# A change to a kernel

A Trainium2 kernel in raw Bass. Each change is traced through the code before it is run; then its result is given, and at the end why.

## The inputs

From the reference program:

~~~python
D_MODEL = 1024
BATCH = 1
SEQ = 512
DEPTH = 2
CHUNK = 64
N_MIXERS = 4
MIX_WIDTH = D_MODEL
GROUP_WIDTH = MIX_WIDTH // N_MIXERS
N_HEADS = 4
HEAD_DIM = GROUP_WIDTH // N_HEADS
CONV_WIDTH = 4
GDN_DK = HEAD_DIM
GDN_DV = HEAD_DIM
DIFF_DH = HEAD_DIM // 2
DIFF_DV = HEAD_DIM
Q_BLOCK = 128
REL_BUCKETS = 32
REL_MAX_DIST = 128
RG_C = 8.0
RG_BLOCKS = N_HEADS
RG_BLOCK_W = GROUP_WIDTH // RG_BLOCKS
GLA_DK = HEAD_DIM // 2
GLA_DV = HEAD_DIM
GLA_RANK = 16
GLA_TAU = 16.0
D_FF = 2816
N_EXPERTS = 8
TOP_K = 2
D_FF_EXPERT = 3584
MOE_BLOCK = 128
N_DENSE = (DEPTH + 1) // 2
N_MOE = DEPTH // 2
EPS = 1e-6
SPLIT_SIZES = (
    N_HEADS * GDN_DK, N_HEADS * GDN_DK, N_HEADS * GDN_DV, N_HEADS * GDN_DV, N_HEADS, N_HEADS,
    N_HEADS * 2 * DIFF_DH, N_HEADS * 2 * DIFF_DH, N_HEADS * DIFF_DV,
    GROUP_WIDTH, GROUP_WIDTH,
    N_HEADS * GLA_DK, N_HEADS * GLA_DK, N_HEADS * GLA_DV, N_HEADS * GLA_DV, GLA_RANK,
)
D_IN = sum(SPLIT_SIZES)
f32 = jnp.float32
~~~

The reference program's inputs, by name, type and shape:

~~~text
x: float32 [1, 512, 1024]
norm_mix: float32 [2, 1024]
w_in: float32 [2, 1024, 3096]
a_conv: float32 [2, 4, 768]
a_A_log: float32 [2, 4]
a_dt_bias: float32 [2, 4]
a_norm: float32 [2, 64]
b_lambda: float32 [2, 4, 32]
b_norm: float32 [2, 64]
rel_bias: float32 [32, 4]
c_conv_w: float32 [2, 4, 256]
c_conv_b: float32 [2, 256]
c_w_a: float32 [2, 4, 64, 64]
c_b_a: float32 [2, 256]
c_w_x: float32 [2, 4, 64, 64]
c_b_x: float32 [2, 256]
c_a_param: float32 [2, 256]
d_w_lr: float32 [2, 16, 128]
d_b_lr: float32 [2, 128]
d_norm: float32 [2, 64]
w_out: float32 [2, 1024, 1024]
norm_ffn: float32 [2, 1024]
ffn_w_gate: float32 [1, 1024, 2816]
ffn_w_up: float32 [1, 1024, 2816]
ffn_w_down: float32 [1, 2816, 1024]
moe_router: float32 [1, 1024, 8]
moe_w_gate: float32 [1, 8, 1024, 3584]
moe_w_up: float32 [1, 8, 1024, 3584]
moe_w_down: float32 [1, 8, 3584, 1024]
norm_final: float32 [1024]
~~~

## The kernel

This version passes the check below. Parts that the changes do not touch are left out, as marked.

~~~python
import math
from contextlib import ExitStack
import numpy as np
import concourse.bass as bass
from concourse import mybir
from concourse.alu_op_type import AluOpType as ALU
F32 = mybir.dt.float32
I32 = mybir.dt.int32
ACT = mybir.ActivationFunctionType
AX = mybir.AxisListType
P = 128
T = 512
NT = T // P
D = 1024
KD = D // P
L = 2
H = 4
HD = 64
CH = 64
NC = T // CH
# ... lines 21 to 24 left out
NE = 8
# ... lines 26 to 49 left out
TILES = [["xc0", "xc1", "gc0", "gc1"], ["sm", "qd", "kd", "rd0"], ["rd1", "k0", "k1", "q0"], "vv",
         ["q1", "v0", "v1", "ga0"], ["ga1", "qb0", "qb1", "kb0"], ["kb1"]]
CONV_A = ["k0", "k1", "q0", "q1", "v0", "v1"]
# ... lines 53 to 97 left out
        self.next = 0
        self.uses = {}
    def take(self, *keys):
        for k in keys:
            b = self.next % NBANK
            self.next += 1
            self.count[b] += 1
            self.uses[k] = (b, self.count[b])
# ... lines 106 to 112 left out
def build(nc, a, out, debug=None):
# ... lines 114 to 116 left out
    def sb(name, shape, dt=F32):
        return ctx.enter_context(nc.sbuf_tensor(name, shape, dt))
    sems = {}
    def sem(name):
        if name not in sems:
            sems[name] = ctx.enter_context(nc.semaphore(name))
        return sems[name]
    def of_layer(l, name, n):
        return PER_LAYER[name] * l + n
# ... lines 126 to 135 left out
    bias = sb("bias", [P, H, T])
# ... lines 137 to 139 left out
    X = sb("X", [P, NT, D])
# ... lines 141 to 146 stand in the diff
        return cst[:, o:o + w]
# ... lines 148 to 150 left out
    def m(off, n, width=512):
        v = M[:, off:off + n * width]
        return v.rearrange("p (n w) -> p n w", n=n) if n > 1 else v
    ident = C("ident")
    TMP = 0
# ... lines 156 to 161 stand in the diff
    sm = m(13824, 1)
    ggc = m(14336, 2)
    PAD = m(15360, 8, 516)
    pads = {n: i for i, n in enumerate(["xc0", "xc1"] + CONV_A)}
    def pad(n):
        return PAD[:, pads[n], 3:515]
# ... lines 168 to 185 left out
    eG = [slot0[:, 4, :], slot0[:, 5, :]]
    kbT = [slot0[:, 6, :], slot0[:, 7, :]]
    wT = slot0[:, 0:2, :]
    vn = slot0[:, 2:4, :].rearrange("p a w -> p (a w)").rearrange("p (t w) -> p t w", t=4)
    uu = slot0[:, 6:8, :].rearrange("p a w -> p (a w)").rearrange("p (t w) -> p t w", t=4)
    kbg = [m(0, 1), m(512, 1)]
    tok_kd, tok_kbg, tok_vb = m(1024, 4, 256), m(2048, 4, 256), m(3072, 4, 256)
    LT = [m(4096, 1), m(4608, 1)]
    Ps = [m(5120, 1), m(5632, 1)]
    rn = m(6144, 1)
# ... lines 196 to 204 stand in the diff
    sgb = m(7168, 2)
# ... lines 206 to 222 left out
    mx = small[:, 76:84].rearrange("p (t c) -> p t c", c=2)
    nmx = small[:, 84:92].rearrange("p (t c) -> p t c", c=2)
# ... lines 225 to 236 left out
    bk = Banks()
    bk.take(("bias", 0), ("bias", 1))
    ffn_place, ffn_per = bk.loop([(g, w) for g in range(2)
                                  for w in ["g0", "u0", "g1", "u1"] + [f"y{i}" for i in range(8)]])
# ... lines 241 to 254 stand in the diff
        bk.take(*[("tr", l, w, p) for w in ("kbg", "kd", "vb") for p in range(2)])
        for n in range(LEVELS):
            for t in range(NT + 1):
                if t < NT:
                    bk.take(("p", l, n, t))
                if n and t:
                    if n < LEVELS - 1:
# ... lines 262 to 281 stand in the diff
            ffn_base = list(bk.count)
# ... lines 283 to 292 left out
    GT = FTE // 4
    exp_per = [p + GT * g + e for p, g, e in zip(pro_per, grp_per, epi_per)]
    def use(key):
        return bk.uses[key]
# ... lines 297 to 299 left out
    def moe_use(turn, key, part, trip=None):
# ... lines 301 to 308 left out
    def claim(pe, u):
        b, n = u
        if not isinstance(n, int) or n > 1:
            pe.wait_ge(bank_free[b], n - 1)
        return ps[b]
    def filled(eng, u):
        eng.wait_ge(bank_full[u[0]], u[1])
        return ps[u[0]]
# ... lines 317 to 323 stand in the diff
    GU0 = FT // 4
# ... lines 325 to 341 left out
    def _(sp):
# ... lines 343 to 355 left out
        for h in range(H):
            src = bass.AP(tensor=toep.tensor, offset=h * P * 640 + 127, ap=[[639, P], [1, T]])
            sp.dma_start(bias[:, h, :], src).then_inc(sem("bias_in"), 16)
        for l in range(L):
# ... lines 360 to 362 left out
            for n, slot in enumerate(w_slots):
                if l == 0 and n == 0:
                    continue
# ... lines 366 to 378 stand in the diff
                    sp.dma_start(RING[:, slot, :], a["w_out"][l, n - 7]).then_inc(w_full[slot], 16)
# ... lines 380 to 436 left out
            sp.dma_start(a[name], ap({"MIX": MIX, "X": X, "HT": HT, "M": M, "small": small})).then_inc(sem("dumped"), 16)
# ... lines 438 to 440 left out
    def _(pe):
        mm = nc.tensor.matmul
        def done(ins, u):
            ins.then_inc(bank_full[u[0]], 1)
# ... lines 445 to 454 left out
        def setup():
            pe.wait_ge(sem("consts_in"), 16)
            pe.wait_ge(sem("rel_in"), 32)
# ... lines 458 to 484 stand in the diff
                for p in range(2):
                    pe.wait_ge(sem("conv_c"), of_layer(l, "conv_c", p + 1))
                    u = use(("rg", l, p, w))
                    done(mm(claim(pe, u)[:], gate_w[:, l, 2 * g + p, :], xcv[p], start=True, stop=True), u)
        def head_sums(l, who):
# ... lines 490 to 501 stand in the diff
# ... lines 502 to 504 left out
            for h in range(H):
# ... lines 506 to 508 left out
                for i in range(NT):
# ... lines 510 to 515 stand in the diff
            for k in range(4):
# ... lines 517 to 519 left out
                for i in range(2):
                    t = 2 * (k // 2) + i
# ... lines 522 to 527 stand in the diff
                u = use(("di", l, p))
# ... lines 529 to 536 left out
            pe.wait_ge(sem("d_state"), of_layer(l, "d_state", NC))
            for p in range(2):
                u = use(("dn", l, p))
                bank = claim(pe, u)
                for c in range(NC):
# ... lines 542 to 548 stand in the diff
# ... lines 549 to 619 left out
        def gdn_scan(l):
# ... lines 621 to 634 left out
            for k in range(2):
                u = use(("u", l, k))
                bank = claim(pe, u)
                for i in range(2):
                    for h in range(H):
                        ins = mm(bank[:, 256 * i + HD * h:256 * i + HD * h + HD], TT[:, 2 * k + i, h * P:(h + 1) * P],
                                 tok_vb[:, 2 * k + i, HD * h:HD * h + HD], start=True, stop=True)
# ... lines 642 to 664 stand in the diff
# ... lines 665 to 674 left out
            for p in range(2):
                u = use(("an", l, p))
                bank = claim(pe, u)
                for c in range(NC):
# ... lines 679 to 720 stand in the diff
            pe.wait_ge(w_full[1], 16 * (3 * l + 3))
            pe.wait_ge(w_full[2], 16 * (3 * l + 3))
# ... lines 723 to 871 left out
# ... lines 872 to 882 stand in the diff
# ... lines 883 to 891 left out
    def _(act):
        fn = nc.scalar.activation
        step = link(act, "act")
        def free(ins, u):
            ins.then_inc(bank_free[u[0]], 1)
# ... lines 897 to 899 left out
        def norm(l, w):
# ... lines 901 to 911 left out
            for d in range(0, KD, 2):
                u = use(("nT", l, w, d))
                free(fn(HT[:, d, :], filled(act, u)[:], ACT.Identity,
                        scale=pcol(l, "g_mix" if w == "m" else "g_ffn", d)), u)
        def setup():
# ... lines 917 to 921 left out
            step(fn(su[:, 4:8], su[:, 0:4], ACT.Exp, scale=-1.0))
# ... lines 923 to 942 stand in the diff
        def rglru(l):
            for w, dst in (("a", rga), ("x", rgx)):
                for p in range(2):
                    u = use(("rg", l, p, w))
                    free(fn(dst[p], filled(act, u)[:], ACT.Sigmoid, bias=pcol(l, "c_b" + w, p)), u)
            for p in range(2):
                act.wait_ge(sem("rg_loga"), of_layer(l, "rg_loga", p + 1))
                fn(rlt[p], rga[p], ACT.Tanh).then_inc(sem("rg_t"), 1)
            for p in range(2):
                fn(rla[p], rga[p], ACT.Exp, scale=-1.0).then_inc(sem("rg_a"), 1)
            for p in range(2):
                act.wait_ge(sem("rg_a"), of_layer(l, "rg_a", p + 1))
                act.wait_ge(sem("rg_t"), of_layer(l, "rg_t", p + 1))
                step(fn(rga[p], rlt[p], ACT.Ln, bias=1.0))
                fn(rga[p], rga[p], ACT.Exp, scale=-1.0).then_inc(sem("rg_r"), 1)
            for p in range(2):
                act.wait_ge(sem("rg_w"), of_layer(l, "rg_w", p + 1))
                fn(rlt[p], rlt[p], ACT.Sqrt).then_inc(sem("rg_q"), 1)
        def square(l, who, src, dst):
            for p in range(2):
                act.wait_ge(sem(f"raw_{who}"), of_layer(l, f"raw_{who}", p + 1))
                fn(dst[p], src[p], ACT.Square).then_inc(sem(f"sq_{who}"), 1)
            for p in range(2):
                u = use(("hs", l, who, p))
# ... lines 967 to 973 stand in the diff
            step(fn(zl, zb, ACT.Abs))
            step(fn(zl, zl, ACT.Exp, scale=-1.0))
            fn(zl, zl, ACT.Ln, bias=1.0).then_inc(sem("d_ln"), 1)
            act.wait_ge(sem("d_dec"), of_layer(l, "d_dec", 1))
            fn(de1, dD1, ACT.Exp, scale=1.0 / 16).then_inc(sem("d_exp"), 1)
            fn(de2, dD1, ACT.Exp, scale=-1.0 / 16).then_inc(sem("d_exp"), 1)
# ... lines 980 to 991 stand in the diff
            for k in range(4):
                act.wait_ge(sem("silu_a"), of_layer(l, "silu_a", k + 1))
                fn(SQ[:, k, :], pad(CONV_A[k]), ACT.Square).then_inc(sem("sq_kq"), 1)
            fn(BG[0:4, :], sm[0:4, :], ACT.Sigmoid).then_inc(sem("beta"), 1)
# ... lines 996 to 1025 left out
        def gdn_scan(l):
            for p in range(2):
                u = use(("w", l, p))
                free(fn(wT[:, p, :], filled(act, u)[:], ACT.Copy), u)
# ... lines 1030 to 1040 stand in the diff
                    w = (i + 1) * P
                    for c in range(2):
# ... lines 1043 to 1059 stand in the diff
            ins = fn(sgb[:, f, :], filled(act, ug)[:], ACT.Silu)
# ... lines 1061 to 1079 left out
        def experts():
# ... lines 1081 to 1108 left out
            for i in range(NT):
                fn(junk, X[:, i, :], ACT.Square, accum_out=ssq[:, i:i + 1]).then_inc(sem("ssq_end"), 1)
# ... lines 1111 to 1113 left out
        setup()
# ... lines 1115 to 1125 stand in the diff
            norm(l, "f")
# ... lines 1127 to 1136 left out
        nc.gpsimd.memset(PAD[:, :, 0:3], 0.0).then_inc(sem("pads"), 1)
        pool.wait_ge(sem("bias_in"), 16 * H)
        nc.gpsimd.memset(bias[0:CH, :, T - CH:T], NEG).then_inc(sem("bias_ready"), 1)
# ... lines 1140 to 1163 left out
    def _(dve):
        v = nc.vector
        step = link(dve, "dve")
        def free(ins, u):
            ins.then_inc(bank_free[u[0]], 1)
# ... lines 1169 to 1207 left out
        def conv(l, src, weights, j, dst, b=None, ready=None):
# ... lines 1209 to 1212 left out
            for k in range(1, 4):
                ins = v.scalar_tensor_tensor(dst, s[:, k:k + 512], w[k], dst, ALU.mult, ALU.add)
                if k < 3:
# ... lines 1216 to 1222 stand in the diff
            free(v.tensor_scalar(qd, filled(dve, u)[:], 32.0 ** -0.5, None, ALU.mult), u)
            u = use(("pj", l, "kd"))
            free(v.tensor_copy(kd, filled(dve, u)[:]), u)
            if l == 0:
                dve.wait_ge(sem("pads"), 1)
# ... lines 1228 to 1239 stand in the diff
                if k < 2:
                    free(v.tensor_scalar(qkb[:, k, :], src[:], 32.0 ** -0.5, None, ALU.mult), u)
                else:
                    free(v.tensor_copy(qkb[:, k, :], src[:]), u)
        def rglru(l):
            for p in range(2):
                evacuated(dve, use(("rg", l, p, "a")))
                v.tensor_scalar(rga[p], rga[p], sp8[:, l, p:p + 1], None, ALU.mult).then_inc(sem("rg_loga"), 1)
            for p in range(2):
                evacuated(dve, use(("rg", l, p, "x")))
                step(v.tensor_tensor(rgx[p], rgx[p], xcv[p], ALU.mult))
                dve.wait_ge(sem("rg_r"), of_layer(l, "rg_r", p + 1))
                v.scalar_tensor_tensor(rlt[p], rlt[p], 2.0, rga[p], ALU.mult, ALU.mult).then_inc(sem("rg_w"), 1)
            for p in range(2):
                dve.wait_ge(sem("rg_q"), of_layer(l, "rg_q", p + 1))
                step(v.tensor_tensor(rgx[p], rgx[p], rlt[p], ALU.mult))
                dve.wait_ge(sem("rg_a"), of_layer(l, "rg_a", p + 1))
                step(v.tensor_tensor_scan(rga[p], rla[p], rgx[p], 0.0, ALU.mult, ALU.add))
                evacuated(dve, use(("pj", l, f"gc{p}")))
                v.tensor_tensor(MIX[:, 4 + p, :], rga[p], ggc[:, p, :], ALU.mult).then_inc(sem("mix"), 1)
        def head_norm(l, who, base, g, gatebuf, const=None):
# ... lines 1261 to 1267 stand in the diff
                    ins = v.scalar_tensor_tensor(o, o, pcol(l, g), gatebuf[:, p, :], ALU.mult, ALU.mult)
# ... lines 1269 to 1272 left out
        def chunks(ap):
# ... lines 1274 to 1280 stand in the diff
            dve.wait_ge(sem("d_ln"), of_layer(l, "d_ln", 1))
            step(v.scalar_tensor_tensor(dD1, zb, 0.0, zl, ALU.min, ALU.subtract))
            step(v.tensor_tensor_scan(dG, C("scanmask"), dD1, 0.0, ALU.mult, ALU.add))
            v.tensor_tensor(chunks(dD1), chunks(dG), at_token(dG, CH // 2), ALU.subtract).then_inc(sem("d_dec"), 1)
            v.tensor_tensor(chunks(dD2), at_token(dG, CH - 1), chunks(dG), ALU.subtract).then_inc(sem("d_dec"), 1)
            dve.wait_ge(sem("d_exp"), of_layer(l, "d_exp", 1))
            v.tensor_tensor(de1, de1, qd, ALU.mult).then_inc(sem("d_prod"), 1)
            dve.wait_ge(sem("d_exp"), of_layer(l, "d_exp", 2))
            v.tensor_tensor(de2, de2, kd, ALU.mult).then_inc(sem("d_prod"), 1)
            dve.wait_ge(sem("d_exp"), of_layer(l, "d_exp", 3))
# ... lines 1291 to 1302 stand in the diff
                    u = use(("du", l, 2 * half + c))
# ... lines 1304 to 1307 left out
                for k in range(4):
# ... lines 1309 to 1312 left out
                    v.scalar_tensor_tensor(dS[:, n + 1, :], dS[:, n, :], chunks(deG)[:, n, CH - 1:CH],
                                           um[k % 2][:, 256 * (k // 2):256 * (k // 2) + 256], ALU.mult,
# ... lines 1315 to 1320 stand in the diff
                evacuated(dve, use(("di", l, p)))
                free(v.tensor_tensor(MIX[:, 6 + p, :], MIX[:, 6 + p, :], bank[:], ALU.add), u)
# ... lines 1323 to 1328 stand in the diff
                x = pad(CONV_A[k])
                v.scalar_tensor_tensor(x, x, 1.0 if k < 2 else HD ** -0.5, SQ[:, k, :], ALU.mult, ALU.mult).then_inc(sem("kq_n"), 1)
            r = slice(32, 36)
            v.tensor_scalar(gt1[r, :], sm[r, :], pcol(l, "a_dt", 0, 32, 36), None, ALU.add).then_inc(sem("a_zb"), 1)
# ... lines 1333 to 1354 left out
                dve.wait_ge(sem("silu_a"), of_layer(l, "silu_a", 5 + p))
# ... lines 1356 to 1371 left out
            for n in range(LEVELS):
                for t in range(NT):
# ... lines 1374 to 1382 left out
                    for w, dst in (("q", Tm), ("qt", TT)):
# ... lines 1384 to 1390 left out
# ... lines 1391 to 1417 stand in the diff
                evacuated(dve, use(("ai", l, p)))
# ... lines 1419 to 1446 stand in the diff
            r = slice(HD * (h % 2), HD * (h % 2) + HD)
            free(v.tensor_copy(MIX[r, 2 + h // 2, :], filled(dve, u)[r, :]), u)
            if h % 2:
                evacuated(dve, u)
                evacuated(dve, use(("ob", l, h - 1)))
                dve.sem_inc(sem("raw_b"), 1)
        def combine(l, n):
            s = n % 2
            w = (n % NT + 1) * P
            dve.wait_ge(sem("prob"), of_layer(l, "prob", 2 * n + 2))
            step(v.reciprocal(rr[:, s, :], rs[:, s, :]))
            step(v.tensor_tensor(rr[:, s, 1:2], rr[:, s, 1:2], nlam[:, l:l + 1], ALU.mult))
            step(v.tensor_scalar(sc[:, 2 * s + 1, 0:w], sc[:, 2 * s + 1, 0:w], rr[:, s, 1:2], None, ALU.mult))
            if n >= 2:
                filled(dve, use(("at", l, (n - 2) // NT, (n - 2) % NT)))
            v.scalar_tensor_tensor(at[:, s, 0:w], sc[:, 2 * s, 0:w], rr[:, s, 0:1], sc[:, 2 * s + 1, 0:w],
                                   ALU.mult, ALU.add).then_inc(sem("attn"), 1)
            dve.wait_ge(sem("attn"), of_layer(l, "attn", n + 1))
# ... lines 1465 to 1590 left out
# ... lines 1591 to 1601 stand in the diff
# ... lines 1602 to 1663 left out
        def tiles(x):
            x = x.reshape(x.shape[:-2] + (KD, P, n, P))
            lead = tuple(range(x.ndim - 4))
            return x.transpose(lead + tuple(len(lead) + k for k in (2, 1, 0, 3)))
# ... lines 1668 to 1672 left out
        "w_in": tiled.reshape(L, len(TILES), P, 4096), "gate_w": gw,
# ... lines 1674 to 1690 left out
~~~

## The check

Each version is built for the chip and then run in the instruction-level simulator with its race detector on. The run must end, and the outputs must be finite and agree with the reference within bounds. A version can fail by a data race, a semaphore race, a deadlock, NaN or inf, wrong values, a read of memory that it has not written, or a refusal by the build. The simulator fills memory that was never written with NaN and refuses most reads of bytes that still belong to an earlier tile.

## Change 1, to the kernel above

~~~diff
--- before.py
+++ after.py
@@ -141,6 +141,7 @@
     HT = sb("HT", [P, KD, T])
     MIX = sb("MIX", [P, KD, T])
     RING = sb("RING", [P, 3, 4096])
+    kb_w = sb("kb_w", [P, KD * P])[:]
     M = sb("M", [P, 19488])
     def C(name):
         o, w = COFF[name]
@@ -156,6 +157,7 @@
     qd, kd = m(6656, 1), m(7168, 1)
     srd = m(7680, 2)
     SQ = m(6656, 4)
+    squares = {"d": [SQ[:, 0, :], SQ[:, 1, :]], "b": [SQ[:, 0, :], SQ[:, 1, :]], "a": [SQ[:, 2, :], SQ[:, 3, :]]}
     vv = m(8704, 4)
     sga = m(10752, 2)
     qkb = m(11776, 4)
@@ -196,9 +198,9 @@
     aS = m(6656, 8, 256)
     BG = pad("xc0")
     gt1, gt2 = pad("xc1"), ggc[:, 0, :]
-    sc = m(0, 4)
-    at = m(2048, 2)
-    aT = [m(3072, 4), ]
+    at = m(0, 2)
+    sc = m(2048, 4)
+    aT = m(4096, 4)
     XN = m(0, 4, 1024)
     junk = m(4096, 1, 1024)
     actb = m(5120, 4)
@@ -241,14 +243,19 @@
     ffn_base = None
     for l in range(L):
         bk.take(*[("nT", l, "m", d) for d in range(KD)])
-        for names in TILES:
-            if names == "vv":
-                bk.take(*[("vv", l, i) for i in range(NT)])
-            else:
-                bk.take(*[("pj", l, n) for n in names])
+        pj = lambda *names: bk.take(*[("pj", l, n) for n in names])
+        pj("xc0", "xc1", "gc0", "gc1", "sm", "qd", "kd", "rd0", "rd1", "k0", "k1", "q0")
         bk.take(*[("rg", l, p, w) for w in "ax" for p in range(2)])
-        bk.take(("z", l), ("dk", l), *[("da", l, h) for h in range(H)], *[("du", l, c) for c in range(4)])
-        bk.take(*[("di", l, p) for p in range(2)], *[("dn", l, p) for p in range(2)], ("hs", l, "d", 0), ("hs", l, "d", 1))
+        bk.take(*[("vv", l, i) for i in range(NT)], ("z", l))
+        pj("q1", "v0")
+        bk.take(("dk", l), *[("da", l, h) for h in range(H)])
+        pj("v1", "ga0")
+        bk.take(*[("du", l, c) for c in range(4)])
+        pj("ga1", "qb0")
+        bk.take(*[("di", l, p) for p in range(2)], *[("dn", l, p) for p in range(2)])
+        pj("qb1", "kb0")
+        bk.take(("hs", l, "d", 0), ("hs", l, "d", 1))
+        pj("kb1")
         bk.take(*[("ss", l, t) for t in range(4)], ("gc", l), *[("gb", l, h) for h in range(H)])
         bk.take(*[("gp", l, p) for p in range(2)], *[("bb", l, p) for p in range(2)])
         bk.take(*[("kk", l, h) for h in range(H)], *[("qk", l, h) for h in range(H)])
@@ -262,20 +269,20 @@
                         bk.take(("q", l, n, t - 1))
                     bk.take(("qt", l, n, t - 1))
         bk.take(("w", l, 0), ("w", l, 1), ("u", l, 0), ("u", l, 1))
-        for c in range(NC):
-            bk.take(("ws", l, c))
-            if c < NC - 1:
-                bk.take(("up", l, c))
-        bk.take(("ai", l, 0), ("ai", l, 1), ("an", l, 0), ("an", l, 1), ("hs", l, "a", 0), ("hs", l, "a", 1))
-        for h in range(H):
-            for i in range(NT):
-                bk.take(("s", l, h, i, 0), ("s", l, h, i, 1))
-                if (h, i) != (0, 0):
-                    bk.take(("at", l) + ((h, i - 1) if i else (h - 1, NT - 1)))
-                if i == 0 and h:
-                    bk.take(("ob", l, h - 1))
+        for n in range(H * NT):
+            if n % 2 == 0:
+                bk.take(("ws", l, n // 2))
+            elif n // 2 < NC - 1:
+                bk.take(("up", l, n // 2))
+            bk.take(("s", l, n // NT, n % NT, 0), ("s", l, n // NT, n % NT, 1))
+            if n > 1:
+                bk.take(("at", l, (n - 2) // NT, (n - 2) % NT))
+            if n > NT and n % NT == 1:
+                bk.take(("ob", l, n // NT - 1))
+        bk.take(("at", l, H - 1, NT - 2))
+        bk.take(("ai", l, 0), ("ai", l, 1), ("an", l, 0), ("an", l, 1))
         bk.take(("at", l, H - 1, NT - 1), ("ob", l, H - 1))
-        bk.take(("hs", l, "b", 0), ("hs", l, "b", 1))
+        bk.take(("hs", l, "a", 0), ("hs", l, "a", 1), ("hs", l, "b", 0), ("hs", l, "b", 1))
         bk.take(*[("wo", l, i, n) for i in range(NT) for n in range(2)])
         bk.take(*[("nT", l, "f", d) for d in range(KD)])
         if l == 0:
@@ -317,7 +324,8 @@
     def evacuated(eng, u):
         eng.wait_ge(bank_free[u[0]], u[1])
     w_full = [sem(f"w_full{s}") for s in range(3)]
-    w_slots = [0, 1, 2, 0, 1, 2, 0, 1, 2]
+    w_slots = [0, 1, 2, 0, 1, 2, None, 1, 2]
+    w_per = [2, 3, 3]
     w_last = lambda l: [("pj", l, t[-1]) if t != "vv" else ("vv", l, NT - 1) for t in TILES]
     gu_full = [sem(f"gu_full{j}") for j in range(4)]
     d_full = [sem(f"d_full{j}") for j in range(2)]
@@ -366,13 +374,16 @@
                 if n < 3:
                     if l:
                         sp.wait_ge(bank_full[use(("f", "y7"))[0]], use(("f", "y7"))[1])
+                elif n == 6:
+                    if l:
+                        filled(sp, use(("pj", l - 1, "kb1")))
                 elif n < 7:
                     sp.wait_ge(bank_full[use(w_last(l)[n - 3])[0]], use(w_last(l)[n - 3])[1])
                 else:
                     u = use(w_last(l)[n - 3])
                     sp.wait_ge(bank_full[u[0]], u[1])
                 if n == 6:
-                    sp.dma_start(RING[:, slot, 0:1024], a["w_in"][l, n, :, 0:1024]).then_inc(w_full[slot], 16)
+                    sp.dma_start(kb_w, a["w_in"][l, n, :, 0:1024]).then_inc(sem("kb_w_full"), 16)
                 elif n < 7:
                     sp.dma_start(RING[:, slot, :], a["w_in"][l, n]).then_inc(w_full[slot], 16)
                 else:
@@ -458,27 +469,31 @@
             for k, (lo, n) in enumerate([(0, 320), (320, 320)]):
                 u = use(("bias", k))
                 done(mm(claim(pe, u)[0:4, 0:n], M[0:32, 640:644], M[0:32, lo:lo + n], start=True, stop=True), u)
-        def project(l):
-            base = 3 * l
-            for n, names in enumerate(TILES):
+        def tiles(l, *names):
+            for name in names:
+                n = next(n for n, load in enumerate(TILES) if name in load)
                 slot = w_slots[n]
-                pe.wait_ge(w_full[slot], 16 * (base + n // 3 + 1))
-                if names == "vv":
-                    w = RING[:, slot, :].rearrange("p (k c) -> p k c", k=KD)
-                    for i in range(NT):
-                        u = use(("vv", l, i))
-                        bank = claim(pe, u)
-                        for k in range(KD):
-                            ins = mm(bank[:], HT[:, k, i * P:(i + 1) * P], w[:, k, :], start=(k == 0), stop=(k == KD - 1))
-                        done(ins, u)
-                    continue
-                w = RING[:, slot, :].rearrange("p (t k c) -> p t k c", t=4, k=KD)
-                for t, name in enumerate(names):
-                    u = use(("pj", l, name))
-                    bank = claim(pe, u)
-                    for k in range(KD):
-                        ins = mm(bank[:], w[:, t, k, :], HT[:, k, :], start=(k == 0), stop=(k == KD - 1))
-                    done(ins, u)
+                if n == 6:
+                    pe.wait_ge(sem("kb_w_full"), 16 * (l + 1))
+                    w = kb_w[:, None, :].rearrange("p t (k c) -> p t k c", k=KD)
+                else:
+                    pe.wait_ge(w_full[slot], 16 * (w_per[slot] * l + n // 3 + 1))
+                    w = RING[:, slot, :].rearrange("p (t k c) -> p t k c", t=4, k=KD)
+                t = TILES[n].index(name)
+                u = use(("pj", l, name))
+                bank = claim(pe, u)
+                for k in range(KD):
+                    ins = mm(bank[:], w[:, t, k, :], HT[:, k, :], start=(k == 0), stop=(k == KD - 1))
+                done(ins, u)
+        def values(l):
+            pe.wait_ge(w_full[0], 16 * (w_per[0] * l + 2))
+            w = RING[:, 0, :].rearrange("p (k c) -> p k c", k=KD)
+            for i in range(NT):
+                u = use(("vv", l, i))
+                bank = claim(pe, u)
+                for k in range(KD):
+                    ins = mm(bank[:], HT[:, k, i * P:(i + 1) * P], w[:, k, :], start=(k == 0), stop=(k == KD - 1))
+                done(ins, u)
         def rglru(l):
             pe.wait_ge(sem("gw_in"), 48)
             for g, w in enumerate("ax"):
@@ -490,12 +505,12 @@
             for p in range(2):
                 pe.wait_ge(sem(f"sq_{who}"), of_layer(l, f"sq_{who}", p + 1))
                 u = use(("hs", l, who, p))
-                done(mm(claim(pe, u)[:], C("onesblk"), SQ[:, p, :] if who != "a" else LTP[p], start=True, stop=True), u)
-        LTP = [LT[0], LT[1]]
-        def gla(l):
+                done(mm(claim(pe, u)[:], C("onesblk"), squares[who][p], start=True, stop=True), u)
+        def gla_decay(l):
             evacuated(pe, use(("pj", l, "sm")))
             u = use(("z", l))
             done(mm(claim(pe, u)[:], wlr[64:80, l, :], sm[64:80, :], start=True, stop=True), u)
+        def gla_scores(l):
             pe.wait_ge(sem("d_prod"), of_layer(l, "d_prod", 4))
             u = use(("dk", l))
             bank = claim(pe, u)
@@ -510,6 +525,7 @@
                     c = slice(i * P, (i + 1) * P)
                     ins = mm(bank[:, c], de2[r, c], de1[r, c], start=True, stop=True)
                 done(ins, u)
+        def gla_updates(l):
             evacuated(pe, use(("dk", l)))
             for i in range(NT):
                 evacuated(pe, use(("vv", l, i)))
@@ -522,6 +538,7 @@
                     ins = mm(bank[:, 256 * i:256 * i + 256], dkt[r, t * P:(t + 1) * P], vv[r, t, 256:512],
                              start=True, stop=True)
                 done(ins, u)
+        def gla_out(l):
             for h in range(H):
                 evacuated(pe, use(("da", l, h)))
             for p in range(2):
@@ -542,7 +559,20 @@
                     ins = mm(bank[:, c * CH:(c + 1) * CH], dS[:, c, P * p:P * p + P], dqg[:, c * CH:(c + 1) * CH],
                              start=True, stop=True)
                 done(ins, u)
+        def project(l):
+            tiles(l, "xc0", "xc1", "gc0", "gc1", "sm", "qd", "kd", "rd0", "rd1", "k0", "k1", "q0")
+            rglru(l)
+            values(l)
+            gla_decay(l)
+            tiles(l, "q1", "v0")
+            gla_scores(l)
+            tiles(l, "v1", "ga0")
+            gla_updates(l)
+            tiles(l, "ga1", "qb0")
+            gla_out(l)
+            tiles(l, "qb1", "kb0")
             head_sums(l, "d")
+            tiles(l, "kb1")
         def gdn(l):
             for n in range(4):
                 pe.wait_ge(sem("sq_kq"), of_layer(l, "sq_kq", n + 1))
@@ -642,23 +672,25 @@
                 done(ins, u)
             evacuated(pe, use(("w", l, 0)))
             evacuated(pe, use(("w", l, 1)))
-            for c in range(NC):
-                t, o = c // 2, CH * (c % 2)
-                pe.wait_ge(sem("a_state"), of_layer(l, "a_state", c + 1))
-                u = use(("ws", l, c))
-                bank = claim(pe, u)
-                for p in range(2):
-                    ins = mm(bank[o:o + CH, p * P:(p + 1) * P], wT[:, p, c * CH:(c + 1) * CH],
-                             aS[:, c, p * P:(p + 1) * P], start=True, stop=True)
-                done(ins, u)
-                if c < NC - 1:
-                    evacuated(pe, use(("ws", l, c)))
-                    u = use(("up", l, c))
-                    bank = claim(pe, u)
-                    for p in range(2):
-                        ins = mm(bank[:, p * P:(p + 1) * P], tok_kd[o:o + CH, t, p * P:(p + 1) * P],
-                                 vn[o:o + CH, t, p * P:(p + 1) * P], start=True, stop=True)
-                    done(ins, u)
+        def scan_out(l, c):
+            o = CH * (c % 2)
+            pe.wait_ge(sem("a_state"), of_layer(l, "a_state", c + 1))
+            u = use(("ws", l, c))
+            bank = claim(pe, u)
+            for p in range(2):
+                ins = mm(bank[o:o + CH, p * P:(p + 1) * P], wT[:, p, c * CH:(c + 1) * CH],
+                         aS[:, c, p * P:(p + 1) * P], start=True, stop=True)
+            done(ins, u)
+        def scan_update(l, c):
+            t, o = c // 2, CH * (c % 2)
+            evacuated(pe, use(("ws", l, c)))
+            u = use(("up", l, c))
+            bank = claim(pe, u)
+            for p in range(2):
+                ins = mm(bank[:, p * P:(p + 1) * P], tok_kd[o:o + CH, t, p * P:(p + 1) * P],
+                         vn[o:o + CH, t, p * P:(p + 1) * P], start=True, stop=True)
+            done(ins, u)
+        def scan_end(l):
             evacuated(pe, use(("ws", l, NC - 1)))
             for h in range(H):
                 evacuated(pe, use(("qk", l, h)))
@@ -679,42 +711,47 @@
                     ins = mm(bank[:, c * CH:(c + 1) * CH], aS[:, c, P * p:P * p + P],
                              pad(f"q{p}")[:, c * CH:(c + 1) * CH], start=True, stop=True)
                 done(ins, u)
-            head_sums(l, "a")
-        def attend(l):
+        def turned(l, n):
+            h, i = n // NT, n % NT
+            pe.wait_ge(sem("attn"), of_layer(l, "attn", n + 1))
+            u = use(("at", l, h, i))
+            bank = claim(pe, u)
+            for j in range(i + 1):
+                ins = nc.tensor.transpose(bank[:, j * P:(j + 1) * P], at[:, n % 2, j * P:(j + 1) * P], ident)
+            done(ins, u)
+        def weigh(l, h):
+            for i in range(NT):
+                evacuated(pe, use(("at", l, h, i)))
+            u = use(("ob", l, h))
+            bank = claim(pe, u)
+            o = HD * (h % 2)
+            for j in range(NT):
+                ins = mm(bank[o:o + HD, j * P:T], vv[:, j, HD * h:HD * h + HD], aT[:, j, j * P:T],
+                         start=(j == 0), stop=(j == NT - 1))
+            done(ins, u)
+        def scan_and_attend(l):
             for n in ("qb0", "qb1", "kb0", "kb1"):
                 evacuated(pe, use(("pj", l, n)))
-            def turn(h, i):
-                n = h * NT + i
-                pe.wait_ge(sem("attn"), of_layer(l, "attn", n + 1))
-                u = use(("at", l, h, i))
-                bank = claim(pe, u)
-                for j in range(i + 1):
-                    ins = nc.tensor.transpose(bank[:, j * P:(j + 1) * P], at[:, n % 2, j * P:(j + 1) * P], ident)
-                done(ins, u)
-            def weigh(h):
-                for i in range(NT):
-                    evacuated(pe, use(("at", l, h, i)))
-                u = use(("ob", l, h))
-                bank = claim(pe, u)
-                o = HD * (h % 2)
-                for j in range(NT):
-                    ins = mm(bank[o:o + HD, j * P:T], vv[:, j, HD * h:HD * h + HD], aT[0][:, j, j * P:T],
-                             start=(j == 0), stop=(j == NT - 1))
-                done(ins, u)
-            for h in range(H):
-                for i in range(NT):
-                    for c in range(2):
-                        r = 64 * (h % 2) + 32 * c
-                        u = use(("s", l, h, i, c))
-                        done(mm(claim(pe, u)[:, 0:(i + 1) * P], qkb[r:r + 32, h // 2, i * P:(i + 1) * P],
-                                qkb[r:r + 32, 2 + h // 2, 0:(i + 1) * P], start=True, stop=True), u)
-                    if i:
-                        turn(h, i - 1)
-                    elif h:
-                        turn(h - 1, NT - 1)
-                        weigh(h - 1)
-            turn(H - 1, NT - 1)
-            weigh(H - 1)
+            for n in range(H * NT):
+                h, i = n // NT, n % NT
+                if n % 2 == 0:
+                    scan_out(l, n // 2)
+                elif n // 2 < NC - 1:
+                    scan_update(l, n // 2)
+                for c in range(2):
+                    r = 64 * (h % 2) + 32 * c
+                    u = use(("s", l, h, i, c))
+                    done(mm(claim(pe, u)[:, 0:(i + 1) * P], qkb[r:r + 32, h // 2, i * P:(i + 1) * P],
+                            qkb[r:r + 32, 2 + h // 2, 0:(i + 1) * P], start=True, stop=True), u)
+                if n > 1:
+                    turned(l, n - 2)
+                if h and i == 1:
+                    weigh(l, h - 1)
+            turned(l, H * NT - 2)
+            scan_end(l)
+            turned(l, H * NT - 1)
+            weigh(l, H - 1)
+            head_sums(l, "a")
             head_sums(l, "b")
         def out_proj(l):
             pe.wait_ge(sem("mix"), of_layer(l, "mix", KD))
@@ -872,11 +909,9 @@
         for l in range(L):
             norm_t(l, "m", X)
             project(l)
-            rglru(l)
-            gla(l)
             gdn(l)
             gdn_scan(l)
-            attend(l)
+            scan_and_attend(l)
             if stop == f"mix{l}":
                 return
             out_proj(l)
@@ -923,20 +958,18 @@
             fn(su[:, 8:12], su[:, 4:8], ACT.Ln, bias=1.0).then_inc(sem("setup_act"), 1)
             act.wait_ge(sem("lam_sums"), 1)
             fn(su[:, 20:24], su[:, 16:20], ACT.Exp).then_inc(sem("setup_act"), 1)
-        def project(l):
-            for names in TILES:
-                if names == "vv":
-                    continue
-                for n in names:
-                    u = use(("pj", l, n))
-                    if n in pads:
-                        free(fn(pad(n), filled(act, u)[:], ACT.Copy), u)
-                    elif n[:2] == "gc":
-                        free(fn(ggc[:, int(n[2]), :], filled(act, u)[:], ACT.Gelu_apprx_tanh), u)
-                    elif n[:2] == "rd":
-                        free(fn(srd[:, int(n[2]), :], filled(act, u)[:], ACT.Silu), u)
-                    elif n[:2] == "ga":
-                        free(fn(sga[:, int(n[2]), :], filled(act, u)[:], ACT.Silu), u)
+        def tiles(l, *names):
+            for n in names:
+                u = use(("pj", l, n))
+                if n in pads:
+                    free(fn(pad(n), filled(act, u)[:], ACT.Copy), u)
+                elif n[:2] == "gc":
+                    free(fn(ggc[:, int(n[2]), :], filled(act, u)[:], ACT.Gelu_apprx_tanh), u)
+                elif n[:2] == "rd":
+                    free(fn(srd[:, int(n[2]), :], filled(act, u)[:], ACT.Silu), u)
+                elif n[:2] == "ga":
+                    free(fn(sga[:, int(n[2]), :], filled(act, u)[:], ACT.Silu), u)
+        def silus(l):
             for k, n in enumerate(CONV_A):
                 act.wait_ge(sem("conv_a"), of_layer(l, "conv_a", k + 1))
                 fn(pad(n), MIX[:, [0, 1, 2, 3, 6, 7][k], :], ACT.Silu).then_inc(sem("silu_a"), 1)
@@ -967,7 +1000,7 @@
                 free(fn(dst[p], filled(act, u)[:], ACT.Ln, scale=1.0 / HD, bias=EPS), u)
                 evacuated(act, u)
                 fn(dst[p], dst[p], ACT.Exp, scale=-0.5).then_inc(sem(f"root_{who}"), 1)
-        def gla(l):
+        def gla_decay(l):
             if l == 0:
                 act.wait_ge(sem("toep_out"), 16)
             evacuated(act, use(("z", l)))
@@ -980,12 +1013,22 @@
             fn(deG, dG, ACT.Exp, scale=1.0 / 16).then_inc(sem("d_exp"), 1)
             act.wait_ge(sem("d_dec"), of_layer(l, "d_dec", 2))
             fn(de3, dD2, ACT.Exp, scale=1.0 / 16).then_inc(sem("d_exp"), 1)
+        def gla_out(l):
+            act.wait_ge(sem("silu_a"), of_layer(l, "silu_a", 6))
+            for p in range(2):
+                u = use(("di", l, p))
+                free(fn(MIX[:, 6 + p, :], filled(act, u)[:], ACT.Copy), u)
+            square(l, "d", [MIX[:, 6, :], MIX[:, 7, :]], squares["d"])
+        def project(l):
+            tiles(l, "xc0", "xc1", "gc0", "gc1", "rd0", "rd1", "k0", "k1", "q0")
+            rglru(l)
+            gla_decay(l)
+            tiles(l, "q1", "v0")
             u = use(("dk", l))
             free(fn(dkt, filled(act, u)[:], ACT.Copy), u)
-            for p in range(2):
-                u = use(("di", l, p))
-                free(fn(MIX[:, 6 + p, :], filled(act, u)[:], ACT.Copy), u)
-            square(l, "d", [MIX[:, 6, :], MIX[:, 7, :]], [SQ[:, 0, :], SQ[:, 1, :]])
+            tiles(l, "v1", "ga0", "ga1")
+            silus(l)
+            gla_out(l)
         def gdn(l):
             filled(act, use(("hs", l, "d", 1)))
             act.wait_ge(sem("mix"), of_layer(l, "mix", 4))
@@ -1030,11 +1073,7 @@
             for k in range(2):
                 u = use(("u", l, k))
                 free(fn(uu[:, 2 * k:2 * k + 2, :], filled(act, u)[:].rearrange("p (t c) -> p t c", t=2), ACT.Copy), u)
-            for p in range(2):
-                u = use(("ai", l, p))
-                free(fn(MIX[:, p, :], filled(act, u)[:], ACT.Copy), u)
-            square(l, "a", [MIX[:, 0, :], MIX[:, 1, :]], LT)
-        def attend(l):
+        def scan_and_attend(l):
             for h in range(H):
                 for i in range(NT):
                     n = h * NT + i
@@ -1043,17 +1082,22 @@
                         act.wait_ge(sem("neg_max"), of_layer(l, "neg_max", n + 1))
                         s = sc[:, 2 * (n % 2) + c, 0:w]
                         fn(s, s, ACT.Exp, bias=nmx[:, n % 2, c:c + 1], accum_out=rs[:, n % 2, c:c + 1]).then_inc(sem("prob"), 1)
-                    if n:
-                        turn(l, n - 1)
+                    if n > 1:
+                        turn(l, n - 2)
+            turn(l, H * NT - 2)
+            for p in range(2):
+                u = use(("ai", l, p))
+                free(fn(MIX[:, p, :], filled(act, u)[:], ACT.Copy), u)
             turn(l, H * NT - 1)
-            square(l, "b", [MIX[:, 2, :], MIX[:, 3, :]], [SQ[:, 0, :], SQ[:, 1, :]])
+            square(l, "a", [MIX[:, 0, :], MIX[:, 1, :]], squares["a"])
+            square(l, "b", [MIX[:, 2, :], MIX[:, 3, :]], squares["b"])
         def turn(l, n):
             h, i = n // NT, n % NT
             if i == 0 and h:
                 filled(act, use(("ob", l, h - 1)))
             u = use(("at", l, h, i))
             w = (i + 1) * P
-            free(fn(aT[0][:, 0:i + 1, i * P:(i + 1) * P], filled(act, u)[:, 0:w].rearrange("p (j c) -> p j c", j=i + 1), ACT.Copy), u)
+            free(fn(aT[:, 0:i + 1, i * P:(i + 1) * P], filled(act, u)[:, 0:w].rearrange("p (j c) -> p j c", j=i + 1), ACT.Copy), u)
         def ffn_act(ug, k, n, f):
             if k is not None:
                 act.wait_ge(sem("act_ready"), k)
@@ -1115,11 +1159,9 @@
         for l in range(L):
             norm(l, "m")
             project(l)
-            rglru(l)
-            gla(l)
             gdn(l)
             gdn_scan(l)
-            attend(l)
+            scan_and_attend(l)
             if stop == f"mix{l}":
                 act.sem_inc(sem("act_end"), 1)
                 return
@@ -1216,7 +1258,7 @@
                     step(ins)
                 else:
                     ins.then_inc(ready, 1)
-        def project(l):
+        def first_tiles(l):
             u = use(("pj", l, "sm"))
             free(v.tensor_copy(sm[:, :], filled(dve, u)[:]), u)
             u = use(("pj", l, "qd"))
@@ -1228,12 +1270,16 @@
             for p in range(2):
                 evacuated(dve, use(("pj", l, f"xc{p}")))
                 conv(l, p, "c_conv", p, xcv[p], pcol(l, "c_cb", p), sem("conv_c"))
+        def values(l):
             for i in range(NT):
                 u = use(("vv", l, i))
                 free(v.tensor_copy(vv[:, i, :], filled(dve, u)[:]), u)
-            for k, n in enumerate(CONV_A):
+        def conv_a(l, *names):
+            for n in names:
+                k = CONV_A.index(n)
                 evacuated(dve, use(("pj", l, n)))
                 conv(l, pads[n], "a_conv", k, MIX[:, [0, 1, 2, 3, 6, 7][k], :], None, sem("conv_a"))
+        def attention_tiles(l):
             for k, n in enumerate(("qb0", "qb1", "kb0", "kb1")):
                 u = use(("pj", l, n))
                 src = filled(dve, u)
@@ -1261,7 +1307,7 @@
             for p in range(2):
                 dve.wait_ge(sem(f"root_{who}"), of_layer(l, f"root_{who}", p + 1))
                 o = MIX[:, base + p, :]
-                step(v.tensor_tensor(o, o, (LT if who == "a" else [SQ[:, 0, :], SQ[:, 1, :]])[p], ALU.mult))
+                step(v.tensor_tensor(o, o, squares[who][p], ALU.mult))
                 if gatebuf is None:
                     ins = v.tensor_scalar(o, o, pcol(l, g), const, ALU.mult, ALU.mult)
                 else:
@@ -1274,7 +1320,7 @@
             return ap.rearrange("p (c w) -> p c w", c=NC)
         def at_token(ap, t):
             return chunks(ap)[:, :, t:t + 1].to_broadcast([P, NC, CH])
-        def gla(l):
+        def gla_decay(l):
             mixed[0] = 2
             u = use(("z", l))
             free(v.tensor_scalar(zb, filled(dve, u)[:], pcol(l, "d_bl"), None, ALU.add), u)
@@ -1291,12 +1337,14 @@
             v.tensor_tensor(dqg, deG, qd, ALU.mult).then_inc(sem("d_prod"), 1)
             dve.wait_ge(sem("d_exp"), of_layer(l, "d_exp", 4))
             v.tensor_tensor(de3, de3, kd, ALU.mult).then_inc(sem("d_prod"), 1)
+        def gla_scores(l):
             v.memset(dS[:, 0, :], 0.0).then_inc(sem("d_state"), 1)
             for h in range(H):
                 u = use(("da", l, h))
                 free(v.tensor_tensor(daT[:, h, :].rearrange("p (t w) -> p t w", t=NT),
                                      filled(dve, u)[:].rearrange("p (t w) -> p t w", t=NT),
                                      C("causal")[:, None, :].to_broadcast([P, NT, P]), ALU.mult), u)
+        def gla_scan(l):
             um = [zb, zl]
             for half in range(2):
                 for c in range(2):
@@ -1315,6 +1363,7 @@
                                            ALU.add).then_inc(sem("d_state"), 1)
                 if half == 0:
                     dve.wait_ge(sem("d_state"), of_layer(l, "d_state", 5))
+        def gla_out(l):
             for p in range(2):
                 u = use(("dn", l, p))
                 bank = filled(dve, u)
@@ -1323,6 +1372,18 @@
                 evacuated(dve, u)
                 dve.sem_inc(sem("raw_d"), 1)
             head_norm(l, "d", 6, "d_g", srd)
+        def project(l):
+            first_tiles(l)
+            rglru(l)
+            conv_a(l, "k0", "k1", "q0")
+            values(l)
+            gla_decay(l)
+            conv_a(l, "q1", "v0")
+            gla_scores(l)
+            conv_a(l, "v1")
+            gla_scan(l)
+            gla_out(l)
+            attention_tiles(l)
         def gdn(l):
             for k in range(4):
                 dve.wait_ge(sem("root_kq"), of_layer(l, "root_kq", k + 1))
@@ -1391,27 +1452,27 @@
                         free(v.tensor_tensor(dst[:, t, :], dst[:, t, :], bank[:], ALU.subtract), u)
         def gdn_scan(l):
             v.memset(aS[:, 0, :], 0.0).then_inc(sem("a_state"), 1)
-            for c in range(NC):
-                t, o = c // 2, CH * (c % 2)
-                r = slice(o, o + CH)
-                u = use(("ws", l, c))
-                bank = filled(dve, u)
-                evacuated(dve, use(("u", l, t // 2)))
-                free(v.tensor_tensor(vn[r, t, :], uu[r, t, :], bank[r, 0:256], ALU.subtract), u)
-                if c == NC - 1:
-                    break
-                u = use(("up", l, c))
-                um = rn[:, 0:256]
-                free(v.tensor_tensor(um, filled(dve, u)[:, 0:256], C("blk_a"), ALU.mult), u)
-                evacuated(dve, u)
-                for p in range(2):
-                    ins = v.scalar_tensor_tensor(aS[:, c + 1, p * P:(p + 1) * P], aS[:, c, p * P:(p + 1) * P],
-                                                 chunks(eG[p])[:, c, CH - 1:CH], um[:, p * P:(p + 1) * P], ALU.mult, ALU.add)
-                    if p:
-                        ins.then_inc(sem("a_state"), 1)
-                    else:
-                        step(ins)
-                dve.wait_ge(sem("a_state"), of_layer(l, "a_state", c + 2))
+        def scan_out(l, c):
+            t, o = c // 2, CH * (c % 2)
+            r = slice(o, o + CH)
+            u = use(("ws", l, c))
+            bank = filled(dve, u)
+            evacuated(dve, use(("u", l, t // 2)))
+            free(v.tensor_tensor(vn[r, t, :], uu[r, t, :], bank[r, 0:256], ALU.subtract), u)
+        def scan_update(l, c):
+            u = use(("up", l, c))
+            um = rn[:, 0:256]
+            free(v.tensor_tensor(um, filled(dve, u)[:, 0:256], C("blk_a"), ALU.mult), u)
+            evacuated(dve, u)
+            for p in range(2):
+                ins = v.scalar_tensor_tensor(aS[:, c + 1, p * P:(p + 1) * P], aS[:, c, p * P:(p + 1) * P],
+                                             chunks(eG[p])[:, c, CH - 1:CH], um[:, p * P:(p + 1) * P], ALU.mult, ALU.add)
+                if p:
+                    ins.then_inc(sem("a_state"), 1)
+                else:
+                    step(ins)
+            dve.wait_ge(sem("a_state"), of_layer(l, "a_state", c + 2))
+        def scan_end(l):
             for p in range(2):
                 u = use(("an", l, p))
                 bank = filled(dve, u)
@@ -1419,28 +1480,33 @@
                 free(v.tensor_tensor(MIX[:, p, :], MIX[:, p, :], bank[:], ALU.add), u)
                 evacuated(dve, u)
                 dve.sem_inc(sem("raw_a"), 1)
+        def scan_and_attend(l):
+            dve.wait_ge(sem("bias_ready"), 1)
+            filled(dve, use(("u", l, 1)))
+            for n in range(H * NT):
+                h, i = n // NT, n % NT
+                if n % 2 == 0:
+                    scan_out(l, n // 2)
+                elif n // 2 < NC - 1:
+                    scan_update(l, n // 2)
+                w = (i + 1) * P
+                s = n % 2
+                for c in range(2):
+                    u = use(("s", l, h, i, c))
+                    free(v.tensor_tensor_reduce(out=sc[:, 2 * s + c, 0:w], in0=filled(dve, u)[:, 0:w],
+                                                in1=bias[:, h, T - w:T], scale=1.0, scalar=-3e38, op0=ALU.add,
+                                                op1=ALU.max, accum_out=mx[:, s, c:c + 1]), u)
+                for c in range(2):
+                    evacuated(dve, use(("s", l, h, i, c)))
+                v.tensor_scalar(nmx[:, s, :], mx[:, s, :], -1.0, None, ALU.mult).then_inc(sem("neg_max"), 1)
+                if n:
+                    combine(l, n - 1)
+                if h and i == 1:
+                    gather(l, h - 1)
+            combine(l, H * NT - 1)
+            scan_end(l)
+            gather(l, H - 1)
             head_norm(l, "a", 0, "a_g", sga)
-        def attend(l):
-            dve.wait_ge(sem("bias_ready"), 1)
-            for h in range(H):
-                for i in range(NT):
-                    n = h * NT + i
-                    w = (i + 1) * P
-                    s = n % 2
-                    for c in range(2):
-                        u = use(("s", l, h, i, c))
-                        free(v.tensor_tensor_reduce(out=sc[:, 2 * s + c, 0:w], in0=filled(dve, u)[:, 0:w],
-                                                    in1=bias[:, h, T - w:T], scale=1.0, scalar=-3e38, op0=ALU.add,
-                                                    op1=ALU.max, accum_out=mx[:, s, c:c + 1]), u)
-                    for c in range(2):
-                        evacuated(dve, use(("s", l, h, i, c)))
-                    v.tensor_scalar(nmx[:, s, :], mx[:, s, :], -1.0, None, ALU.mult).then_inc(sem("neg_max"), 1)
-                    if n:
-                        combine(l, n - 1)
-                    if i == 0 and h:
-                        gather(l, h - 1)
-            combine(l, H * NT - 1)
-            gather(l, H - 1)
             head_norm(l, "b", 2, "b_g", None, const=1.0 - (0.8 - 0.6 * math.exp(-0.3 * l)))
         def gather(l, h):
             u = use(("ob", l, h))
@@ -1591,11 +1657,9 @@
         for l in range(L):
             norm(l, "m", X, X)
             project(l)
-            rglru(l)
-            gla(l)
             gdn(l)
             gdn_scan(l)
-            attend(l)
+            scan_and_attend(l)
             if stop == f"mix{l}":
                 dve.wait_ge(sem("x_back"), 16 * (l + 1))
                 dve.sem_inc(sem("dve_end"), 1)
~~~

### Trace

1. The hunks in order, with what each touches.
   - Buffers: `kb_w` is added (1024 fp32, 4 KiB per partition). `squares` is added. `at`, `sc`, `aT` move to M columns 0..1023, 2048..4095 and 4096..6143.
   - Bank table: the projection takes are interleaved with rg/z/dk/da/du/di/dn/hs, and the scan takes with the attention takes.
   - Loads: `w_slots[6]` becomes None, `w_per = [2, 3, 3]`, and tile 6 goes to `kb_w` under `kb_w_full`.
   - PE: `project` is split into `tiles`, `values` and gla pieces. The scan and attention merge into `scan_and_attend`.
   - ACT: `tiles`, `silus`, `gla_decay`, `gla_out`, and a merged scan.
   - DVE: `first_tiles`, `values`, `conv_a`, four gla parts, `attention_tiles`, and a merged scan.

2. Weight loads. Slot 0 now receives loads n=0 and n=3, two per layer. The wait for n=0 is 16*(2l+1), and `values` waits 16*(2l+2). Slots 1 and 2 receive three each (n=1,4,7 and n=2,5,8), so `w_per` 3 is right, and the unchanged `3 * l + 3` wait in out_proj agrees. `kb_w_full` reaches 16(l+1). The layer-1 reload waits on `kb1` of layer 0. Nothing is wrong here.

3. Operand shapes and space. `kb_w[:, None, :]` rearranged with k=8 gives [p,1,8,128], and `TILES[6].index("kb1")` is 0, so the stationary slice is 128x128. The growth is 4 KiB per partition. The printed large tensors (bias 8192, X, HT and MIX 16384 each, RING 49152, M 77952, kb_w 4096) make 188544 bytes. The remaining tensors are left out, so no total can be formed.

4. Moved attention buffers. `sc` now covers `tok_kbg` and `tok_vb` (2048..4095), which the w and u matmuls read. DVE first executes `filled(dve, use(("u", l, 1)))`. The Trainium skill states that MATMULs start and complete in program order, so the earlier w and u reads are finished by then. `at` (0..1023) leaves `tok_kd` (1024..2047), which `scan_update` still reads, untouched. `aT` covers `LT` and `Ps`, both left by the `a` squares, which now use SQ 2 and 3.

5. Bank order in the new projection. Does the take order equal the PE issue order? With nT at positions 0..7 of the layer, the takes are:
   - xc0 8, xc1 9, gc0 10, gc1 11, sm 12, qd 13, kd 14, rd0 15, rd1 16, k0 17, k1 18, q0 19
   - rg 20..23, vv 24..27, z 28, q1 29, v0 30, dk 31, da 32..35, v1 36, ga0 37
   - du 38..41, ga1 42, qb0 43, di 44..45, dn 46..47, qb1 48, kb0 49, hs 50..51, kb1 52

   PE `project` calls its pieces in that same order, so the filled counts are consistent.

6. Claims. `claim` waits `bank_free[b]` at `n - 1`, so each use waits for the previous user of its bank to be evacuated. `take` goes round `self.next % NBANK`. The value of NBANK is left out, but a projection output spans 512 fp32, one whole bank, and the Trainium skill gives 8 banks per partition, so NBANK is at most 8. Taking 8, position k waits for k-8.
   - First trips: vv0 (24) waits for rd1 (16), which ACT frees before `rglru`. z (28) waits for rg a0 (20), which ACT frees with the sigmoid.
   - Middle: da0 (32) waits for vv0 (24), freed by DVE `values`, which precedes `gla_decay`. du0 (38) waits for v0 (30), and du1 (39) for dk (31), both freed by ACT. du2, du3, ga1 and qb0 (40..43) wait for da0..da3, freed in DVE `gla_scores`.
   - Later: di0 and di1 (44, 45) wait for v1 and ga0, freed by ACT. dn0 to kb0 (46..49) wait for du0..du3, freed by DVE `gla_scan`.
   - hs d 0 (50) waits for ga1 (42), which ACT frees before `silus`.
   - hs d 1 (51) waits for qb0 (43). This one needs its freeing line.

7. Who frees qb0? The ACT `tiles` list contains no qb or kb name. The only evacuation is in DVE `attention_tiles`: `free(v.tensor_scalar(qkb[:, k, :], src[:], 32.0 ** -0.5, ...), u)`. DVE `project` ends with `gla_scan(l)`, `gla_out(l)`, `attention_tiles(l)`. So qb0 stays in its bank until `gla_out` has returned.

8. What does `gla_out` need on DVE? Its last line is `head_norm(l, "d", 6, "d_g", srd)`, whose loop begins `dve.wait_ge(sem(f"root_{who}"), of_layer(l, f"root_{who}", p + 1))`. For p=1 this needs `root_d` at 2 in layer 0. ACT `square` makes that second increment only after `filled(act, u)` for ("hs", l, "d", 1), then Ln, then Exp. That fill is the PE matmul in `head_sums(l, "d")`, `done(mm(claim(pe, u)[:], C("onesblk"), squares[who][p], ...), u)`, and it must claim the bank first.

9. The cycle at layer 0:
   - PE at hs d 1 waits in `claim` for qb0's bank to be freed.
   - DVE at `head_norm` p=1 waits for `root_d` 2 and reaches `attention_tiles` only afterwards.
   - ACT at `square` waits for hs d 1 to be filled.

   Could another increment satisfy any of these waits? `bank_free` of that bank reaches the required count only when qb0's evacuation posts, since the earlier users have already been counted in `n - 1`. `root_d` is incremented only by `square`. Nothing on SP or Pool can help.

10. Does the finding depend on NBANK being exactly 8? The uses after qb0 are di0 +1, di1 +2, dn0 +3, dn1 +4, qb1 +5, kb0 +6, hs0 +7, hs1 +8. With N from 1 to 8, the use at +N waits for qb0 and is issued no later than hs1. Every smaller N therefore blocks at or before the same place.

11. The old order for comparison: all the projection came first, DVE emptied qb0..kb1 inside its `project`, and `gla` with its hs d followed. That wait therefore had an earlier producer on DVE. The reordering left PE's qb0 ahead of hs d while it moved qb0's evacuation on DVE behind DVE's wait for hs d.

12. The merged scan. The takes run ws/up, s pair, at(n-2), and ob at n%4==1 with n>4. PE issues at n=5: `scan_update(2)`, s pair, `turned(3)`, `weigh(0)`, which matches. DVE `combine(n-1)` waits for at(n-3), which PE turned in trip n-1. At the end, at 14, ai, an, at 15, ob 3 and the hs entries agree with PE. No second cycle shows there.

13. Overlaps of rglru and gla scratch with HT or slot 0 hang on left-out definitions and are not judged.

14. Weighing: the circular wait of step 9 does not depend on timing. It occurs in the first layer before any output exists, and the printed lines close every side of it. The forecast is that the run will stop with PE, ACT and DVE waiting on each other.

Verdict before the run: it deadlocks (chance of passing: 4 in 100).

### Result

The version deadlocked.

~~~text
DeadlockException: Deadlock detected!
simulate(): machine quiescent with 14 timeline(s) still parked — deadlock:
  Core 0: ACT waits for PE, PE waits for ACT.
  The program has branches, so an instruction said to be still to come may never run.
  Core 0: ACT is stuck at I-5979 (Activation, kernel.py:1000): bank_full5 (Sem105) is 6 and must be >= 7. PE I-697 (Matmult, kernel.py:508) would add 1, but PE is stuck at it; 80 more instructions would add to it.
  Core 0: PE is stuck at I-697 (Matmult, kernel.py:508): bank_free5 (Sem113) is 5 and must be >= 6. ACT I-5979 (Activation, kernel.py:1000) would add 1, but ACT is stuck at it; 60 more instructions would add to it.
  Core 0: PL is stuck at I-6885 (EventSemaphore, just before kernel.py:1197): bank_free4 (Sem112) is 7 and must be >= 9. ACT I-6032 (Activation, kernel.py:1059) would add 1, but comes 39 instructions after
~~~

## Trying a fix

Step 9 found this cycle: PE's `bank_free5` at 5, short of 6, lacks qb0's evacuation on DVE, while ACT awaits `bank_full5` 7 from hs d 1. The repair must free qb0 before DVE's `gla_out`; kb1 must stay behind, since PE fills it after hs d.

~~~diff
--- before.py
+++ after.py
@@ -1280,6 +1280,7 @@
                 evacuated(dve, use(("pj", l, n)))
                 conv(l, pads[n], "a_conv", k, MIX[:, [0, 1, 2, 3, 6, 7][k], :], None, sem("conv_a"))
-        def attention_tiles(l):
-            for k, n in enumerate(("qb0", "qb1", "kb0", "kb1")):
+        def attention_tiles(l, *names):
+            for n in names:
+                k = ("qb0", "qb1", "kb0", "kb1").index(n)
                 u = use(("pj", l, n))
                 src = filled(dve, u)
@@ -1383,6 +1384,7 @@
             conv_a(l, "v1")
             gla_scan(l)
+            attention_tiles(l, "qb0")
             gla_out(l)
-            attention_tiles(l)
+            attention_tiles(l, "qb1", "kb0", "kb1")
         def gdn(l):
             for k in range(4):
~~~

PE fills qb0 before di, so DVE can free it without needing hs d; hs d 1 then gets its bank. Counts do not change, and `qkb` was written before gla in the old order too, so that scratch should not overlap it. The remaining risk is a race hidden behind the deadlock, in the merged scan or in buffers whose definitions are left out. A pass is more likely than not. Chance of passing: 75 in 100.

The patched version passed the check.

The pass confirms that the cycle is gone and shows no second fault; the patched version was not run on a chip. The patch cures the fault and gives up no part of the change; DVE only copies qb0 ahead of its dn work. "The repair must free qb0 before DVE's `gla_out`" is too strict: inside `gla_out`, ahead of `head_norm`, would also do. "kb1 must stay behind" is too strict as well: once qb0 is freed, kb1 needs to stay behind only the two increments of `raw_d`, since PE's hs d matmuls wait for the squares that follow them and not for `head_norm`.

## Why change 1 failed

The rule comes from the code: `claim` waits for the bank's previous use to be freed, and each engine stream meets its waits in order. Before the change, DVE emptied qb0 in `project`, ahead of every wait of `gla`. The message names ACT I-5979 as a source of the missing increment of `bank_free5`, but that instruction evacuates hs d 1 itself; by the bank table the increment due before it is that of qb0 on DVE, whose own wait the printed part of the message does not show. A chip would hang too: the Trainium skill lists unsatisfiable semaphore waits as a cause of hangs. Not run there.

The trace in hindsight. The verdict before the run was right. Steps 7 to 9 decided it, and they hold. Step 4 errs on one point: the `a` squares had been in `LT` alone, not in `Ps`; nothing turns on it. It also did not mention that `at` covers `kbg`. The recount of positions 8 to 52 in step 5 agrees, as does hs d 1 (51) against qb0 (43). Step 6 took NBANK as 8 with its value left out; the message's counts 5, 6 and 7 fit 8, and step 10 showed that smaller values block too. Step 12 found no second cycle in the merged scan, and the patched version passes with that scan unchanged. Step 13 left the overlaps that rest on left-out lines unjudged; the check of the patched version reported nothing there.

To carry over. When matmul issue order is interleaved over rotating PSUM banks, list for each use the earlier use of its bank and check that the engine freeing it does so before any wait that depends on the new use.
